# Token-mixing block with grouped top-two expert routing and gated layer embeddings

A Trainium2 kernel in Tile, and a series of changes to it. Each change is traced through the code, then its result is given.

The kernel normalizes 512 tokens, mixes them, adds a projected residual and normalizes again, then routes each token to two of 32 experts. Expert work runs in slots of 128 rows: token rows are gathered from h1d, transposed and multiplied by streamed weights, and the output of a one-hot matmul is added back into tok. The embedding gates are cut into quanta, ten to a ple_unit, which fill pops between expert steps. Two tc.If blocks, second and overflow, handle tokens beyond the fixed capacities and borrow weight buffers as scratch. Tile orders engines and DMAs by tile dependencies, while tags with one or two slots and rotating PSUM banks decide when buffers are reused.

## The inputs

The reference program's inputs, by name, type and shape:

~~~text
x: float32 [1, 512, 1024]
p: float32 [1, 1, 512, 256]
ln_in_g: float32 [1024]
ln_in_b: float32 [1024]
w_in: float32 [1, 1024, 2048]
conv_w: float32 [1, 3, 512]
conv_b: float32 [1, 512]
pool_w: float32 [1, 4, 128, 128]
pool_scale: float32 [1, 512]
w_out: float32 [1, 1024, 1024]
ln1_g: float32 [1, 1024]
ln1_b: float32 [1, 1024]
w_rg: float32 [1, 1024, 4]
b_rg: float32 [1, 4]
w_re: float32 [1, 4, 1024, 8]
b_re: float32 [1, 4, 8]
w_gate: float32 [1, 4, 8, 1024, 256]
w_up: float32 [1, 4, 8, 1024, 256]
w_down: float32 [1, 4, 8, 256, 1024]
w_pg: float32 [1, 1024, 1024]
b_pg: float32 [1, 1024]
w_ple: float32 [1, 256, 1024]
ln2_g: float32 [1, 1024]
ln2_b: float32 [1, 1024]
~~~

## The kernel

This version passes the check below. Parts that the changes do not touch are left out, as marked.

~~~python
import numpy as np
from contextlib import ExitStack
import concourse.bass as bass
import concourse.tile as tile
from concourse import mybir
from concourse.bass import ds
from concourse._compat import with_exitstack
F32 = mybir.dt.float32
F32R = mybir.dt.float32r
BF16 = mybir.dt.bfloat16
F16 = mybir.dt.float16
U32 = mybir.dt.uint32
I32 = mybir.dt.int32
AF = mybir.ActivationFunctionType
OP = mybir.AluOpType
AX = mybir.AxisListType
PSUM = bass.MemoryType.PSUM
DRAM = bass.MemoryType.DRAM
P = 128
T = 512
NC = T // P
D = 1024
KD = D // P
E = 32
EPG = 8
NG = 4
F = 256
CK = 3
WINDOWS = (2, 4, 8, 16)
ALPHA = 2.0 ** 0.25
EPS = 1e-5
NST = 4
SEQ = 'qhpqhpqpppp'
_Q = [tuple((18 + 4 * i + j, 32) for j in range(4)) for i in range(3)]
_H = [((4, 96), (30, 32)), ((5, 96), (31, 32))]
_P = [((6 + 2 * i, 64), (7 + 2 * i, 64)) for i in range(6)]
ORDER_S = [tuple((e, 32) for e in range(NST))] + [{"q": _Q, "h": _H, "p": _P}[k].pop(0) for k in SEQ]
# ... lines 38 to 54 left out
NS = len(SLOTS)
NOV = 8
NL = NS + 1
MORE = NS * P - 32
# ... lines 59 to 66 left out
NPAR = _n
NPA = _c["lb"].stop
ROWS = ("ln_in_g", "ln_in_b", "ln1_g", "ln1_b", "ln2_g", "ln2_b", "b_pg")
BIG = 8192.0
# ... lines 71 to 115 left out
def block_kernel(ctx: ExitStack, tc: tile.TileContext, I, out):
    nc = tc.nc
    V, A, G, PE, SP = nc.vector, nc.scalar, nc.gpsimd, nc.tensor, nc.sync
    const = ctx.enter_context(tc.tile_pool(name="const", bufs=1))
    p1 = ctx.enter_context(tc.tile_pool(name="p1", bufs=1))
    small = ctx.enter_context(tc.tile_pool(name="small", bufs=1))
    ps = ctx.enter_context(tc.tile_pool(name="ps", bufs=1, space=PSUM))
    dram = ctx.enter_context(tc.tile_pool(name="dram", bufs=1, space=DRAM))
# ... lines 124 to 126 left out
    def pst(tag, nm="", shape=(P, 512), dt=F32):
        _pi[0] += 1
        banks[tag].append(banks[tag].pop(0))
        return ps.tile(list(shape), dt, tag=f"b{banks[tag][-1]}", name=f"{tag}{_pi[0]}_{nm}")
    def sm(nm, *shape, dt=F32, tag=None, bufs=1):
        return small.tile([P, *shape], dt, tag=tag or nm, bufs=bufs, name=nm)
    def s32(nm, *shape, dt=F32):
        return small.tile([E, *shape], dt, tag=nm, name=nm)
    def tmp(tag, bufs, shape, nm, dt=F32):
        return p1.tile(shape, dt, tag=tag, bufs=bufs, name=nm)
    par = const.tile([P, NPAR], F32, name="par")
    C = {k: par[:, v] for k, v in _c.items()}
    idn = C["ident"]
    tok = const.tile([P, NC, D], F32, name="tok")
    wrt = const.tile([P, KD, 40], F32, name="wrt")
    ob = const.tile([P, P], BF16, name="ob")
    ub = const.tile([P, P], BF16, name="ub")
    onr = const.tile([P, P], F32R, name="onr")
    onf = onr.bitcast(F32)
    eps_t = const.tile([P, 1], F32, name="eps_t")
    sgn = const.tile([P, 1], F32, name="sgn")
    h1d = dram.tile([1 + T, D], F32, name="h1d")
    SLOT = {}
    def mm3(o, lh, ll, rh, rl, start, stop):
        PE.matmul(o, lh, rh, start=start, stop=False)
        PE.matmul(o, lh, rl, start=False, stop=False)
        PE.matmul(o, ll, rh, start=False, stop=stop)
    stt_, mvt, rst, nmt = {}, {}, {}, {}
    def ln_part(key, src, h, n=2):
        if h == 0:
            stt_[key] = sm(f"st{key}", n, 6, tag=f"st{n}", bufs=4)
        V.bn_stats(stt_[key][:, h, :], src[:, h * (D // n):(h + 1) * (D // n)])
    def ln_var(key):
        mvt[key] = sm(f"mv{key}", 2, tag="mv", bufs=4)
        V.bn_aggr(mvt[key], stt_[key])
        rst[key] = sm(f"rs{key}", 1, tag="rs", bufs=4)
        A.activation(rst[key], mvt[key][:, 1:2], AF.Sqrt, bias=eps_t)
    def ln_rs(key):
        V.reciprocal(rst[key], rst[key])
    def ln_nm(key):
        nmt[key] = sm(f"nm{key}", 1, tag="nm", bufs=4)
        V.tensor_scalar(nmt[key], mvt[key][:, 0:1], rst[key], -1.0, OP.mult, OP.mult)
    def hint(label):
        tc.no_sync_barrier()
        tc.mark_branch_hint_location(label, engines=[mybir.EngineType.PE])
        tc.no_sync_barrier()
    raws, wsp = {}, {}
    def load_raw(n, parts=1):
        raws[n] = tmp(f"raw{n % 2}", 1, [P, 2, D], f"raw_{n}")
        if n < 8:
            src = I["win"][ORDER[n]]
        else:
            src = I["wout"][n - 8].rearrange("p (j k) n -> p j (k n)", j=2)
        for j in range(parts):
            js = slice(j * 2 // parts, (j + 1) * 2 // parts)
            SP.dma_start(raws[n][:, js, :], src[:, js, :])
# ... lines 183 to 194 left out
    def w_high(n, j, copy):
        copy(wsp[n][0][j], raws[n][:, j, :])
    def w_low(n, j, eng, ks=slice(0, D)):
        eng.tensor_sub(wsp[n][1][j][:, ks], raws[n][:, j, ks], wsp[n][0][j][:, ks].bitcast(F32))
    def split(n, js=(0, 1), eng=None):
        if n not in wsp:
            parts(n)
        for j in js:
            w_high(n, j, A.copy)
            w_low(n, j, eng or V)
    ORDER = [4, 2, 0, 6, 7, 5, 3, 1]
# ... lines 206 to 239 left out
    hps = {}
    def norm0(c, eng, hs=(0, 1)):
        for h in hs:
            t = tok[:, c, h * 512:(h + 1) * 512]
            if eng is A:
                A.activation(t, t, AF.Identity, bias=nmt[c], scale=rst[c])
            elif eng is G:
                G.tensor_scalar(t, t, rst[c], nmt[c], OP.mult, OP.add)
            else:
                V.tensor_scalar(t, t, mvt[c][:, 0:1], rst[c], OP.subtract, OP.mult)
    def place0(half, k):
        return PLACE[k] if half == 0 else (k // 2, k % 2)
    PLACE = [(0, 0), (1, 0), (2, 0), (2, 1), (3, 0), (3, 1), (4, 0), (5, 0)]
    def tr0(half, c, ks):
        if half not in hps:
            hps[half] = [pst("t", f"h{half}") for _ in range(4)]
            if half == 0:
                hps[half] += [pst("u", f"h{half}") for _ in range(2)]
        for k in ks:
            b, i = place0(half, k)
            PE.transpose(hps[half][b][:, i * 256 + c * P:i * 256 + (c + 1) * P],
                         tok[:, 2 * half + c, k * P:(k + 1) * P], idn)
# ... lines 262 to 273 left out
    def high0(half, kk):
        sl = slice(half * 256, half * 256 + 256)
        A.copy(hTh2[kk][:, :, sl], fulls[half, kk])
    def low0(half, kk, eng):
        sl = slice(half * 256, half * 256 + 256)
        eng.tensor_sub(hTl2[kk][:, :, sl], fulls[half, kk], hTh2[kk][:, :, sl].bitcast(F32))
# ... lines 280 to 292 left out
    LO, HI = slice(0, 512), slice(512, D)
# ... lines 294 to 365 left out
    yTl = [tmp(f"yl{i}", 1, [P, KD, 256], f"yTl{i}", F32R) for i in range(2)]
    def put_y(k, full):
        for i in range(2):
            f = full[:, i * 256:(i + 1) * 256]
            A.copy(yTh[i][:, k, :], f)
            V.tensor_sub(yTl[i][:, k, :], f, yTh[i][:, k, :].bitcast(F32))
# ... lines 372 to 374 left out
    def pool_w():
        w = poolw.rearrange("p g n -> p (g n)")
        A.copy(pws[0], w)
        V.tensor_sub(pws[1], w, pws[0].bitcast(F32))
# ... lines 379 to 395 left out
    def pool_split(g):
        i, m = 2 * (g % 2), pm[g]
        A.copy(px[:, i, :], m)
        V.tensor_sub(px[:, i + 1, :], m, px[:, i, :].bitcast(F32))
    def pool_b(g):
        o = pst("t", f"pw{g}")
        gs = slice(g * P, (g + 1) * P)
        i = 2 * (g % 2)
        mm3(o, pws[0][:, gs], pws[1][:, gs], px[:, i, :], px[:, i + 1, :], True, True)
        fy.reverse()
        full = fy[0]
        V.tensor_scalar_mul(full, o, C["psc"][:, g:g + 1])
        put_y(4 + g, full)
# ... lines 409 to 432 left out
    def residual0():
# ... lines 434 to 439 left out
        for j in range(2):
            SP.dma_start(bc1[:, j, :], I["rows"][2 + j:3 + j].broadcast_to([P, D]))
        return bc1
    wrg, rbb = const.tile([P, KD, 40], F32, name="wrg"), const.tile([P, 40], F32, name="rbb")
    b1r = {}
    def router_prep(kk):
        for k in range(4 * kk, 4 * kk + 4):
            G.tensor_scalar(wrg[:, k, :], wrt[:, k, :], C["l1g"][:, k:k + 1], 0.0, OP.mult, OP.add)
        b1r[kk] = tmp("full", 2, [P, 4, 40], f"b1r{kk}")
        ks = slice(4 * kk, 4 * kk + 4)
        G.tensor_tensor(b1r[kk], wrt[:, ks, :], C["l1b"][:, ks].unsqueeze(2).broadcast_to([P, 4, 40]), OP.mult)
    def router_bias():
        a, b = b1r[0], b1r[1]
        G.tensor_add(a, a, b)
        G.tensor_add(a[:, 0:2, :], a[:, 0:2, :], a[:, 2:4, :])
        G.tensor_add(a[:, 0, :], a[:, 0, :], a[:, 1, :])
    def router_bias2():
        p = pst("t", "rb")
        PE.matmul(p[:, 0:40], onf, b1r[0][:, 0, :], start=True, stop=True)
        V.tensor_tensor(rbb, p[:, 0:40], C["rb"], OP.add)
    ple = {}
    def ple_bias():
        raw, hi = tmp("vp", 1, [34, 512], "bpgr"), tmp("pm", 1, [34, 512], "bpgh", F32R)
        r = tmp("rw", 1, [P, 512], "bpg", F32R)
        bm = ple["bm"] = sm("bm", 2, dt=F32R)
        G.memset(r.bitcast(F32), 0.0)
        for h in range(2):
            hs = slice(32 * h, 32 * h + 2)
            b, bh, one2 = raw[hs, :], hi[hs, :], idn[hs, 32 * h + 1:32 * h + 2]
            SP.dma_start(b, I["rows"][6:7, h * 512:(h + 1) * 512].broadcast_to([2, 512]))
            G.tensor_add(bm[:, h:h + 1], idn[:, 32 * h:32 * h + 1], idn[:, 32 * h + 1:32 * h + 2])
            G.tensor_scalar(sgn[hs, :], one2, -2.0, 1.0, OP.mult, OP.add)
            G.tensor_copy(bh, b)
            G.tensor_scalar(b, b, one2, 0.0, OP.mult, OP.add)
            G.tensor_scalar(bh.bitcast(F32), bh.bitcast(F32), sgn[hs, :], 0.0, OP.mult, OP.add)
            G.tensor_add(r[hs, :], b, bh.bitcast(F32))
        ple["b"] = r
    def ple_loads():
        ple["pT"] = [tmp(("vp", "pm")[k], 1, [P, T], f"pT{k}") for k in range(2)]
        for k in range(2):
            SP.dma_start(ple["pT"][k], I["pT"][:, k, :])
    def ple_loads2(j):
        ple["w", j] = tmp("sp", 2, [P, 2, 256], f"wple{j}")
        SP.dma_start(ple["w", j], I["wple"][j])
    pend = []
    for n in range(8):
        b = ORDER[n]
        for j in range(2):
            if n == 1:
# ... lines 489 to 536 left out
    W = {}
    regs = {}
    clk, ready = {"pe": 0.0, "dma": -2.0}, {}
    def pump(n=99, eng=SP):
        while pieces and n and len(free) + 90 * (pieces[0][0] == "rest") > keep[0]:
            n -= 1
# ... lines 543 to 548 left out
            if kind == "rest":
                SP.dma_start(W["x", r, j][0][:, 1024:], I["wx"][ds(regs[r], 1), j, :, 1024:].rearrange("o p n -> p (o n)"))
                ready["x", r, j] = clk["dma"] + 2.0
                continue
            tag = free.pop(0)
            w = tmp(tag, 1, [P, 2048], f"w_{kind}{r}_{j}")
            if kind == "pg":
                eng.dma_start(w, I["wpg"][r])
            elif r < NST:
                eng.dma_start(w, I["wx"][r, j])
            else:
                if r not in regs or eng is not SP:
                    reg = eng.value_load(regs["eid"][r:r + 1, 0:1], min_val=0, max_val=E - 1)
                    if eng is SP:
                        regs[r] = reg
                else:
# ... lines 565 to 571 left out
    def done(*keys):
        for k in keys:
            tag = W.pop(k)[1]
            if tag is None:
                continue
            if tag == "bc" and len(pieces) < 26:
                bc2.append(tmp("bc", 1, [P, 2, D], "bc2"))
            elif k[0] == "x" and k[2] == YK and not ytags:
                ytags.append(tag)
            else:
                free.append(tag)
        pump()
    lrow = {}
    def last_load():
        for i, tag in enumerate(("vp", "pm", "sp", "sp")):
            lrow[i] = tmp(tag, 2 if tag == "sp" else 1, [1, 512], f"row2{i}")
            G.dma_start(lrow[i], I["rows"][4 + i // 2:5 + i // 2, (i % 2) * 512:(i % 2) * 512 + 512])
    def last_rows():
        assert bc2
        for i in range(4):
            G.partition_broadcast(bc2[0][:, i // 2, (i % 2) * 512:(i % 2) * 512 + 512], lrow[i])
    h1T = tmp("h1T", 1, [P, KD, T], "h1T")
    korder = [0, 1, 4, 5, 6, 7, 2, 3]
    def wout(c, j, mid=None):
        o = pst("u", f"o{c}{j}")
        h, l = wsp[8 + j]
        i, cs = c // 2, slice((c % 2) * P, (c % 2 + 1) * P)
        for n, k in enumerate(korder):
            if mid and n == 2:
# ... lines 601 to 604 left out
        def add():
            V.tensor_add(tok[:, c, js], tok[:, c, js], o[:, 0:256])
            ln_part(f"1{c}", tok[:, c, :], j, 4)
        return add
    def ln1(c):
        key = f"1{c}"
        ln_var(key)
        ln_rs(key)
        for h in range(2):
            hs = slice(h * 512, (h + 1) * 512)
            V.tensor_scalar(tok[:, c, hs], tok[:, c, hs], mvt[key][:, 0:1], rst[key], OP.subtract, OP.mult)
    xnT = {}
    def tr1(c):
        for kk in range(2):
            pt = pst("t", f"tr{c}{kk}")
            for k in range(4):
                PE.transpose(pt[:, k * P:(k + 1) * P], tok[:, c, (4 * kk + k) * P:(4 * kk + k + 1) * P], idn)
            xnT[c, kk] = fy[kk].rearrange("p (k t) -> p k t", t=P)
            (V.tensor_copy if kk == 1 and c < 3 else A.copy)(xnT[c, kk], pt.rearrange("p (k t) -> p k t", t=P))
    def h1t(c):
        for k in range(KD):
            A.activation(h1T[:, k, c * P:(c + 1) * P], xnT[c, k // 4][:, k % 4, :], AF.Identity,
                         bias=C["l1b"][:, k:k + 1], scale=C["l1g"][:, k:k + 1])
    def affine1(c, eng=G):
        G.tensor_mul(tok[:, c, :], tok[:, c, :], bc1[:, 0, :])
        G.tensor_add(tok[:, c, :], tok[:, c, :], bc1[:, 1, :])
        eng.dma_start(h1d[1 + c * P:1 + (c + 1) * P, :], tok[:, c, :])
    def scale1(c):
        G.tensor_scalar(tok[:, c, :], tok[:, c, :], ALPHA, 0.0, OP.mult, OP.add)
    L = sm("L", NC, 40)
# ... lines 635 to 638 left out
    def router(c):
        rps[c] = pst("t", f"lg{c}")
        for k in range(KD):
            PE.matmul(rps[c][:, 0:40], xnT[c, k // 4][:, k % 4, :], wrg[:, k, :], start=(k == 0), stop=(k == KD - 1))
    def route(c):
        V.tensor_tensor(L[:, c, :], rps[c][:, 0:40], rbb, OP.add)
        ig, ie = sm("ig", 8, dt=U32), sm("ie", EPG, dt=U32)
        og, sel, es, oe = sm("og", NG), sm("sel", NG, EPG), sm("es", EPG), sm("oe", 2, EPG)
        V.max(mg[:, c, :], L[:, c, 0:8])
        V.max_index(ig, mg[:, c, :], L[:, c, 0:8])
        V.tensor_tensor(og, C["iota"][:, 0:NG], ig[:, 0:1].broadcast_to([P, NG]), OP.is_equal)
        ogb = og.unsqueeze(2).broadcast_to([P, NG, EPG])
        V.tensor_tensor(sel, L[:, c, 8:].rearrange("p (g e) -> p g e", g=NG), ogb, OP.mult)
        V.tensor_reduce(es, sel.rearrange("p g e -> p e g"), AX.X, OP.add)
        V.max(me[:, c, :], es)
        V.max_index(ie, me[:, c, :], es)
        V.tensor_tensor(oe, C["iota"][:, 0:EPG].unsqueeze(1).broadcast_to([P, 2, EPG]),
                        ie[:, 0:2].unsqueeze(2).broadcast_to([P, 2, EPG]), OP.is_equal)
        V.tensor_tensor(A12[:, :, c, :].rearrange("p i (g e) -> p i g e", g=NG),
                        ogb.unsqueeze(1).broadcast_to([P, 2, NG, EPG]),
                        oe.unsqueeze(2).broadcast_to([P, 2, NG, EPG]), OP.mult)
        V.tensor_tensor(Ab[:, c, :], A12[:, 0, c, :], A12[:, 1, c, :], OP.add)
    quanta, hold, sgp = [], [], {}
    def ple_unit(j, c):
        cs, js = slice(c * P, (c + 1) * P), slice(j * 256, (j + 1) * 256)
        st = {}
        def emb(k):
            if k == 0:
                st["z"] = pst("u" if j == 0 and c >= 2 else "q", f"pg{j}{c}")
                if c % 2 == 0:
                    sgp[j] = tmp("ct", 2, [P, 2, 256], f"sgp{j}{c}")
                st["s"] = sgp[j][:, c % 2, :]
            PE.matmul(st["z"][:, 256:512], ple["pT"][k][:, cs], ple["w", j][:, k, :], start=(k == 0), stop=(k == 1))
            if k == 1 and c == NC - 1 and j < 2:
                ple_loads2(j + 2)
                clk["dma"] = max(clk["dma"], clk["pe"] + 1.5) + 0.73
                ready["w", j + 2] = clk["dma"] + WLAG
        def gate(k):
            g = st["z"][:, 0:256]
            PE.matmul(g, h1T[:, k, cs], W["pg", j, 0][0][:, k * 256:(k + 1) * 256], start=(k == 0), stop=False)
            if k < KD - 1:
                return
            PE.matmul(g, ple["bm"][:, j // 2:j // 2 + 1].broadcast_to([P, P]), ple["b"][:, (j % 2) * 256:(j % 2 + 1) * 256],
                      start=False, stop=True)
            A.activation(st["s"], g, AF.Sigmoid)
            def add():
                V.tensor_mul(st["s"], st["z"][:, 256:512], st["s"])
                G.tensor_add(tok[:, c, js], tok[:, c, js], st["s"])
            if hold:
                hold.append(add)
            else:
                add()
            if c == NC - 1:
                done(("pg", j, 0))
        quanta.extend([(j, lambda k=k: emb(k)) for k in range(2)] + [(j, lambda k=k: gate(k)) for k in range(KD)])
    def there():
        if not quanta:
            return False
        j = quanta[0][0]
        return j == 0 or (("pg", j, 0) in W and max(ready["pg", j, 0], ready.get(("w", j), 0)) < clk["pe"])
    def fill(n):
        while n > 0 and quanta and (n > 500 or there()):
            quanta.pop(0)[1]()
            clk["pe"] += 0.43
            n -= 1
    def fill_until(*keys):
        t, n = max(ready[k] for k in keys), 0
        while there() and clk["pe"] + 0.43 * LEAN < t and n < MAXF:
            fill(1)
            n += 1
        clk["pe"] = max(clk["pe"], t)
# ... lines 710 to 753 left out
    for j in range(4):
        for c in range(NC):
            ple_unit(j, c)
    fill(FILL[0])
    tr1(3)
    h1t(3)
    affine1(3, A)
    free.append("bc")
    pump(PUMPS[1], A)
    fill(FILL[1])
    router(3)
    free.append("mx")
    fill(FILL[2])
    route(3)
    e64 = sm("e64", NST, tag="og")
    G.tensor_scalar(e64, C["iota"][:, 0:NST], 32.0, 64.0, OP.mult, OP.add)
    cnp = pst("t", "cnt")
    for c in range(NC):
        PE.matmul(cnp[0:E, 0:E], ob[:, 0:E], Ab[:, c, :], start=(c == 0), stop=(c == NC - 1))
    for c in range(NC):
        PE.matmul(cnp[0:E, E:E + 1], Ab[:, c, :], ob[:, 0:1], start=(c == 0), stop=(c == NC - 1))
    kr, kc, cnt = s32("kr", E), s32("kc", 1), s32("cnt", 1)
    V.scalar_tensor_tensor(kr, cnp[0:E, 0:E], 64.0, C["keyrow"][0:E, :], OP.mult, OP.add)
    V.scalar_tensor_tensor(kc, cnp[0:E, E:E + 1], 64.0, C["keycol"][0:E, :], OP.mult, OP.add)
    cmp = s32("cmp", E, dt=BF16)
    V.tensor_scalar(cmp, kr, kc, None, OP.is_lt)
    V.tensor_copy(cnt, cnp[0:E, E:E + 1])
    rkp = pst("t", "rank")
# ... lines 782 to 784 left out
    et, ef = s32("et", E), s32("ef", 1)
    V.tensor_tensor(et, roT, C["iota"][0:E, 0:E], OP.mult)
    V.tensor_reduce(ef, et, AX.X, OP.add)
    fill(FILL[3])
    enp = pst("t", "ends")
    PE.matmul(enp[:, 0:E], endr, roT, start=True, stop=True)
    ends = sm("ends", E)
    V.tensor_copy(ends, enp[:, 0:E])
    pos = pst("t", "pos")
    pos3 = pos[:, 0:NC * E].rearrange("p (c e) -> p c e", e=E)
    for c in range(NC):
        for c2 in range(c + 1):
            PE.matmul(pos3[:, c, :], ob if c2 < c else ub, Ab[:, c2, :], start=(c2 == 0), stop=False)
        PE.matmul(pos3[:, c, :], g0r, roT, start=False, stop=True)
    fill(FILL[4])
    def bcE(a):
        return a.unsqueeze(1).broadcast_to([P, NC, E])
    gp = sm("gp", NC, E)
    V.tensor_tensor(gp, pos3, bcE(ends), OP.is_ge)
    V.scalar_tensor_tensor(gp, gp, BIG, pos3, OP.mult, OP.add)
    g4, g5 = gp[:, :, 0:NST], sm("g5", NC, NST, tag="oe")
    V.tensor_tensor(g5, pos3[:, :, 0:NST], e64.unsqueeze(1).broadcast_to([P, NC, NST]), OP.is_ge)
    V.scalar_tensor_tensor(g5, g5, BIG, pos3[:, :, 0:NST], OP.mult, OP.add)
    V.scalar_tensor_tensor(g4, g5, float(MORE), g4, OP.add, OP.min)
    gq = sm("gq", 2 * NC, E)
    def lists(gp, iotas, ns, nm, oq):
        V.tensor_tensor(gq.rearrange("p (i c) e -> p i c e", i=2), A12,
                        gp.unsqueeze(1).broadcast_to([P, 2, NC, E]), OP.mult)
        gi, si = sm("gi", 2 * NC, 1, dt=I32), sm("si", 2 * NC, 1, dt=I32)
        with nc.allow_low_precision(reason="whole numbers"):
            V.tensor_reduce(gi, gq, AX.X, OP.add)
        V.tensor_scalar(si, gi, 7, None, OP.arith_shift_right)
        gm = sm("gm", 2 * NC, 1, dt=I32)
        V.tensor_scalar(gm, gi, 127, None, OP.bitwise_and)
        osl = sm("osl", 2 * NC, ns, dt=F16, tag="osl")
        V.tensor_tensor(osl, iotas.unsqueeze(1).broadcast_to([P, 2 * NC, ns]),
                        si.broadcast_to([P, 2 * NC, ns]), OP.is_equal)
        r = sm("r0", 2, NC, ns, dt=F16)
        G.tensor_tensor(r, osl.rearrange("p (i c) s -> p i c s", i=2),
                        C["tok1"].unsqueeze(1).unsqueeze(3).broadcast_to([P, 2, NC, ns]), OP.mult)
        oq = oq.rearrange("p (a q) -> p a q", q=P)
        V.tensor_tensor(oq, C["iota"][:, 0:P].unsqueeze(1).broadcast_to([P, 2 * NC, P]),
                        gm.broadcast_to([P, 2 * NC, P]), OP.is_equal)
        tp = pst("t", f"tab{nm}")
        for a in range(2 * NC):
            PE.matmul(tp[:, 0:ns], oq[:, a, :], r[:, a // NC, a % NC, :], start=(a == 0), stop=(a == 2 * NC - 1))
        idx, tkf, non = sm("idx" + nm, ns, dt=I32), sm("tkf" + nm, ns), sm("non", ns)
        V.tensor_scalar(non, tp[:, 0:ns], 0.0, BIG, OP.is_equal, OP.mult)
        V.tensor_tensor(idx, tp[:, 0:ns], non, OP.add)
        V.tensor_scalar(tkf, tp[:, 0:ns], -1.0, None, OP.add)
        return oq, osl, idx, tkf
    def slot_weights(oq, osl, ns, nm, ob_):
        tp = pst("t", f"wt{nm}")
        ob_ = ob_.rearrange("p (a q) -> p a q", q=P)
        V.tensor_copy(ob_, oq)
        for j in range(3):
            r3 = sm(f"r3{j}", 2 * NC, ns, dt=BF16, tag=f"r{(j + 1) % 3}")
            V.tensor_tensor(r3, osl, wparts[j].rearrange("p i c -> p (i c)").unsqueeze(2).broadcast_to(
                [P, 2 * NC, ns]), OP.mult)
            for a in range(2 * NC):
                PE.matmul(tp[:, 0:ns], ob_[:, a, :], r3[:, a, :], start=(j == 0 and a == 0),
                          stop=(j == 2 and a == 2 * NC - 1))
        wsl = sm("wsl" + nm, ns)
        V.tensor_copy(wsl, tp[:, 0:ns])
        return wsl
    xgs, xTs, gps, ohs, acts, aTs, ys = {}, {}, {}, {}, {}, {}, {}
    def gather(s, idx, i, dst=None):
        xgs[s] = xrow[s % 2] if dst is None else dst
        clk["dma"] += 1.46
        G.indirect_dma_start(out=xgs[s], out_offset=None, in_=h1d,
                             in_offset=bass.IndirectOffsetOnAxis(ap=idx[:, i:i + 1], axis=0),
                             bounds_check=T, oob_is_err=False)
    def xtr(s, dst=None):
        xTs[s] = tmp("x2", 1, [P, KD, P], f"xT{s}") if dst is None else dst
        for kk in range(2):
            pt = pst("t", f"xt{s}{kk}")
            for k in range(4):
                PE.transpose(pt[:, k * P:(k + 1) * P], xgs[s][:, (4 * kk + k) * P:(4 * kk + k + 1) * P], idn)
            A.copy(xTs[s][:, 4 * kk:4 * kk + 4, :], pt.rearrange("p (k t) -> p k t", t=P))
    def gate_up(s, lanes, kh, mid=None):
        if kh == 0:
            gps[s] = pst("g", f"gu{s}")
        g = gps[s]
        for k in range(4 * kh, 4 * kh + 4):
            if mid and k % 4 == 2:
                mid()
            for q, m, r in lanes:
                PE.matmul(g[q:q + m, :], xTs[s][:, k, q:q + m],
                          W["x", r, kh][0][:, (k % 4) * 512:(k % 4 + 1) * 512],
                          start=(k == 0), stop=(k == KD - 1), tile_position=(0, q))
        clk["pe"] += 3.45
        done(*[("x", r, kh) for r in dict.fromkeys(r for _, _, r in lanes)])
    def act(s, wsl, tkf, i, oh=None, sa=None):
        g = gps[s]
        sa = tmp("ct", 2, [P, 2, F], f"sa{s}") if sa is None else sa
        A.activation(sa[:, 0, :], g[:, 0:F], AF.Sigmoid)
        if s == NS - 1:
            ln_pool(1, 512, D)
        V.tensor_mul(sa[:, 0, :], g[:, 0:F], sa[:, 0, :])
        V.scalar_tensor_tensor(sa[:, 1, :], g[:, F:2 * F], wsl[:, i:i + 1], sa[:, 0, :], OP.mult, OP.mult)
        acts[s] = sa
        if s == NS - 1:
            return
        ohs[s] = tmp("cv", 2, [P, T], f"oh{s}", F32R) if oh is None else oh
        V.tensor_scalar(ohs[s], C["iota"], tkf[:, i:i + 1], None, OP.is_equal)
    def atr(s, dst=None):
        pt = pst("t", f"at{s}")
        for c in range(2):
            PE.transpose(pt[:, c * P:(c + 1) * P], acts[s][:, 1, c * P:(c + 1) * P], idn)
        aTs[s] = tmp("full", 2, [P, 2, P], f"aT{s}") if dst is None else dst
        A.copy(aTs[s], pt[:, 0:2 * P].rearrange("p (c t) -> p c t", t=P))
    def down(s, lanes, y2=None):
        if s == NS - 1:
            y2 = ys[s] = tmp("x2", 1, [P, 2, 512], f"y{s}")
        else:
            if y2 is None:
                y2 = tmp(ytags[0], 1, [P, 2, D], f"y{s}", F32R)
                ys[s] = yh, yl = y2[:, 0, :], y2[:, 1, :]
            else:
                ys[s] = yh, yl = y2, None
        yp = [pst("gt"[h] if s == NS - 1 else "u", f"y{s}{h}") for h in range(2)]
        for c, h in ((0, 0), (0, 1), (1, 0), (1, 1)) if s == NS - 1 else ((0, 0), (1, 0), (0, 1), (1, 1)):
            hs = slice(h * 512, (h + 1) * 512)
            for q, m, r in lanes:
                PE.matmul(yp[h][q:q + m, :], aTs[s][:, c, q:q + m],
                          W["x", r, 2][0][:, c * D + h * 512:c * D + (h + 1) * 512],
                          start=(c == 0), stop=(c == 1), tile_position=(0, q))
            if c == 0:
                continue
            if s == NS - 1:
                A.copy(y2[:, h, :], yp[h])
                continue
            A.copy(yh[:, hs], yp[h])
            if yl is not None:
                V.tensor_sub(yl[:, hs], yp[h], yh[:, hs].bitcast(F32))
        clk["pe"] += 3.6
        done(*[("x", r, 2) for r in dict.fromkeys(r for _, _, r in lanes)])
    def scatter(s, cs=range(NC), mid=None, hs=(0, 1)):
        yh, yl = ys[s]
        for c in cs:
            for h in hs:
                if mid and h:
                    mid()
                w = slice(h * 512, (h + 1) * 512)
                o = pst("u", f"sc{s}{c}{h}")
                PE.matmul(o, ohs[s][:, c * P:(c + 1) * P], yh[:, w], start=True, stop=yl is None)
                if yl is not None:
                    PE.matmul(o, ohs[s][:, c * P:(c + 1) * P], yl[:, w], start=False, stop=True)
                V.tensor_add(tok[:, c, w], tok[:, c, w], o)
            clk["pe"] += 0.88
# ... lines 935 to 970 left out
    mo, nsec_t = small.tile([NST, 1], BF16, tag="ig", name="mo"), small.tile([1, 1], I32, tag="ie", name="nsec")
# ... lines 972 to 974 left out
    V.tensor_copy(nsec_t, nsp[0:1, 0:1])
    nsec = nc.values_load(nsec_t[0:1, 0:1], min_val=0, max_val=NST)
    hint("second")
    xtr(0)
    gather(2, idx, 2)
    wsl = slot_weights(oq, osl, NL, "m", tmp("cv", 2, [P, T], "oqb").bitcast(BF16))
    for add in hold[1:]:
        add()
# ... lines 983 to 986 left out
    nov_t = small.tile([1, 1], I32, tag="nov", name="nov")
    def units():
        capp, capb = pst("t", "cap"), s32("capb", 1, dt=BF16)
        V.tensor_copy(capb, C["capcol"][0:E, :])
        PE.matmul(capp[0:E, 0:1], roT, capb, start=True, stop=True)
        V.tensor_tensor(ov, cnt, capp[0:E, 0:1], OP.subtract)
        V.tensor_scalar(ui, ov, 0.0, 31.0, OP.max, OP.add)
        V.tensor_scalar(ui, ui, 5, None, OP.arith_shift_right)
        V.tensor_copy(u, ui)
    def units_sum():
        nvp = pst("t", "nov")
        PE.matmul(nvp[0:1, 0:1], u, ob[0:E, 0:1], start=True, stop=True)
        V.tensor_copy(nov_t, nvp[0:1, 0:1])
    def reload(spare):
        for k in spare:
            _, r, i = k
            reg = regs[r] if r in regs else SP.value_load(regs["eid"][r:r + 1, 0:1], min_val=0, max_val=E - 1)
            SP.dma_start(W[k][0], I["wx"][ds(reg, 1), i, :, :].rearrange("o p n -> p (o n)"))
    def second(spare):
        kept = dict(clk)
        with tc.If(nsec > 0, label="second"):
            a, b = [W[k][0] for k in spare]
            lanes = [(q, m, ("b", r)) for q, m, r in SLOTS[0]]
            for _, _, r in SLOTS[0]:
                for i in range(3):
                    W["x", ("b", r), i] = (W["x", r, i][0], None)
            gather(NS, idx, NS, a[:, 0:D])
            xtr(NS, a[:, D:2 * D].rearrange("p (k t) -> p k t", t=P))
            for kh in range(2):
                gate_up(NS, lanes, kh)
            act(NS, wsl, tkf, NS, b[:, D:D + T], b[:, D + T:].rearrange("p (c n) -> p c n", c=2))
            atr(NS, a[:, 0:2 * P].rearrange("p (c t) -> p c t", c=2))
            down(NS, lanes, b[:, 0:D])
            scatter(NS)
            reload(spare)
        clk.update(kept)
    def overflow(nov, spare):
        kept = dict(clk)
        with tc.If(nov > 0, label="over"):
            place = [W[k][0] for k in spare]
            ocp, orp, eop = pst("t", "offc"), pst("t", "offr"), pst("u", "eov")
            scr, rest, xgo = place[4], place[5], place[6][:, 0:D]
            oho, yo = rest[:, 0:T], rest[:, T:T + D]
            wf, wi = rest[:, T + D:T + D + E], rest[:, T + D + E:T + D + 4 * E].bitcast(I32)
            fa, fb = scr[:, 0:512], scr[0:E, 512:640].bitcast(BF16)
            base, go = fa[:, 0:E], fa[:, P:P + NC * E].rearrange("p (c e) -> p c e", e=E)
            ur, om, om2 = fb[:, 0:P], fb[:, P:P + E], fb[:, P + E:P + 2 * E]
# ... lines 1034 to 1036 left out
            V.tensor_tensor(offe, off, u, OP.add)
            V.tensor_scalar(om, C["iota"][0:E, 0:E], off, None, OP.is_ge)
            V.tensor_scalar(om2, C["iota"][0:E, 0:E], offe, None, OP.is_lt)
            V.tensor_tensor(om, om, om2, OP.mult)
            V.tensor_copy(ur, C["ecol"][0:E, :].broadcast_to([E, P]))
            PE.matmul(eop[:, 0:E], ur, om, start=True, stop=True)
            V.tensor_scalar(wf, eop[:, 0:E], 3.0 * P, C["tok1"][:, 0:1], OP.mult, OP.add)
            for i in range(3):
                V.tensor_scalar(wi[:, i * E:(i + 1) * E], wf, i * P - 1.0, None, OP.add)
            V.tensor_copy(ur, u.broadcast_to([E, P]))
            PE.matmul(orp[:, 0:E], ur, ub[0:E, 0:E], start=True, stop=True)
            V.scalar_tensor_tensor(base, orp[:, 0:E], 32.0, ends, OP.mult, OP.subtract)
            V.tensor_scalar(base[:, 0:NST], base[:, 0:NST], -32.0, None, OP.add)
            V.tensor_scalar(go, gp, BIG, 2.0 * BIG, OP.is_lt, OP.mult)
            V.tensor_tensor(go, go, gp, OP.add)
            V.tensor_tensor(go, go, bcE(base), OP.add)
            V.tensor_scalar(go, go, -BIG, None, OP.add)
            oqo, oslo, idxo, tkfo = lists(go, C["iota"][:, 0:NOV], NOV, "o", scr[:, 1024:1536].bitcast(F16))
            wslo = slot_weights(oqo, oslo, NOV, "o", scr[:, 1536:2048].bitcast(BF16))
            def quad(j):
                s = NL + j
                lanes = [(32 * l, 32, ("v", j, l)) for l in range(4)]
                def load(i):
                    for l in range(4):
                        k = i * E + 4 * j + l
                        G.indirect_dma_start(out=place[l], out_offset=None, in_=I["wx"].rearrange("e i p n -> (e i p) n"),
                                             in_offset=bass.IndirectOffsetOnAxis(ap=wi[:, k:k + 1], axis=0),
                                             bounds_check=3 * E * P - 1, oob_is_err=False)
                        W["x", ("v", j, l), i] = (place[l], None)
                gather(s, idxo, j, xgo)
                xtr(s, scr[:, 0:D].rearrange("p (k t) -> p k t", t=P))
                for kh in range(2):
                    load(kh)
                    gate_up(s, lanes, kh)
                act(s, wslo, tkfo, j, oho, scr[:, D:D + 512].rearrange("p (c n) -> p c n", c=2))
                atr(s, scr[:, D + 512:D + 768].rearrange("p (c t) -> p c t", c=2))
                load(2)
                down(s, lanes, yo)
                scatter(s)
                if j + 1 < NOV:
                    with tc.If(nov > 4 * (j + 1)):
                        quad(j + 1)
            quad(0)
            reload(spare)
        clk.update(kept)
    tsp, sel, zr = {}, {}, []
    def split_tok(c, eng):
        hs, ls = tsp["h"][:, c, :], tsp["l", c // 2][:, c % 2, :]
        A.copy(hs, tok[:, c, :])
        eng.tensor_sub(ls, tok[:, c, :], hs.bitcast(F32))
        tsp[c] = (hs, ls)
    def token_column(*tag):
        t = tmp(*tag, [P, P], "tkc")
        V.tensor_copy(t, tkf[:, NS - 1:NS].broadcast_to([P, P]))
        return t
    def token_row(t):
        pt = pst("t", "tkr")[:, 0:P]
        PE.transpose(pt, t, idn)
        return pt
    def selectors(pt):
# ... lines 1097 to 1101 left out
        for i, k in enumerate((s - 2, s - 1, "own")):
            sel[k] = sr[:, NC + i, :]
            V.tensor_scalar(sel[k], pt, tkf[:, (s - 2 + i):(s - 1 + i)], None, OP.is_equal)
        sf = sel["own"] = sel["own"].bitcast(F32)
        dn_, to, to3 = sm("drop", 2), sm("to", 1, dt=I32), sm("to3", 1, dt=I32)
        drop, neg = dn_[:, 0:1], dn_[:, 1:2]
        tu = tmp("ct", 2, [P, P], "tu")
        V.tensor_tensor(tu, sf, C["utri"], OP.mult)
        V.tensor_reduce(drop, tu, AX.X, OP.add)
        V.tensor_scalar(neg, tkf[:, s:s + 1], 0.0, None, OP.is_lt)
        V.tensor_tensor(drop, drop, neg, OP.add)
        V.tensor_scalar(drop, drop, 1.0, BIG, OP.min, OP.mult)
        V.tensor_tensor(to, drop, tkf[:, s:s + 1], OP.add)
        sel["to"] = to
# ... lines 1116 to 1118 left out
        sel["to3"] = to3
    def take(key, rows, start=False):
        for h in range(2):
            for i in range(2):
                PE.matmul(zr[h], sel[key], rows[i][:, h * 512:(h + 1) * 512], start=start and i == 0, stop=False)
    def take_own(h):
        PE.matmul(zr[h], sel["own"], ys[NS - 1][:, h, :], start=False, stop=True)
    def ln_dve(c):
        key = f"2{c}"
        for h in range(2):
            ln_part(key, tok[:, c, :], h)
        mvt[key] = sm(f"mv{key}", 2, tag="mv", bufs=4)
        V.bn_aggr(mvt[key], stt_[key])
        nmt[key] = None
    def ln_sqrt(c):
        key = f"2{c}"
        rst[key] = sm(f"rs{key}", 1, tag="rs", bufs=4)
        A.activation(rst[key], mvt[key][:, 1:2], AF.Sqrt, bias=eps_t)
    def ln_pool(c, lo, hi):
        key = f"2{c}"
        if nmt[key] is None:
            ln_nm(key)
        nm = nmt[key]
        for a in range(lo, hi, 512):
            b = min(a + 512, hi)
            t = tok[:, c, a:b]
            A.activation(t, t, AF.Identity, bias=nm, scale=rst[key])
            G.tensor_mul(t, t, bc2[0][:, 0, a:b])
        t = tok[:, c, lo:hi]
        G.tensor_add(t, t, bc2[0][:, 1, lo:hi])
    def affine_a(c, lo=0, hi=D):
        t = tok[:, c, lo:hi]
        V.scalar_tensor_tensor(t, t, mvt[f"2{c}"][:, 0:1], bc2[0][:, 0, lo:hi], OP.subtract, OP.mult)
    def affine_b(c, lo=0, hi=D):
        t = tok[:, c, lo:hi]
        V.scalar_tensor_tensor(t, t, rst[f"2{c}"], bc2[0][:, 1, lo:hi], OP.mult, OP.add)
    stores = []
    def store(c, lo=0, hi=D):
        stores.append(SP.dma_start(out[c * P:(c + 1) * P, lo:hi], tok[:, c, lo:hi]))
    def put(to, rows):
        return G.indirect_dma_start(out=out, out_offset=bass.IndirectOffsetOnAxis(ap=to[:, 0:1], axis=0),
                                    in_=rows, in_offset=None, bounds_check=T - 1, oob_is_err=False)
    def last_slot(lanes):
# ... lines 1162 to 1164 left out
        def first():
            scatter(p, (0,))
            ln_dve(0)
            ln_sqrt(0)
            scatter(p, (1,))
            ln_rs("20")
            ln_pool(0, 0, D)
            store(0)
# ... lines 1173 to 1214 left out
        V.scalar_tensor_tensor(row, row, rst[key], bc2[0][:, 1, :], OP.mult, OP.add)
        tc.declare_no_dep(put(sel["to"], row).ins, s3.ins, reason="disjoint rows")
    held, keep[0] = keep[0], 99
    second([k for k in W if k[0] == "x" and k[1] >= NST][-2:])
    keep[0] = held
    gate_up(0, SLOTS[0], 0)
# ... lines 1221 to 1223 left out
    for s in range(NS):
# ... lines 1225 to 1232 left out
        if s == OVS:
            held, keep[0] = keep[0], 99
            mine = {r for _, _, r in lanes}
            overflow(nov, [k for k in W if k[0] == "x" and k[1] >= NST and k[1] not in mine][-7:])
            keep[0] = held
        if s == NS - 2:
            zr.extend(pst("q", f"zr{h}") for h in range(2))
            for c in range(NC):
                take(c, tsp[c], c == 0)
            free += [tsp["tag", i] for i in range(2)]
            pump()
            last_rows()
        if end:
            assert not pieces
            keep[0] = 0
            last_slot(lanes)
            break
        if s:
            fill_until(*[("x", r, 0) for r in rs])
            if s == NS - 4:
                t = token_column("cv", 2)
            gate_up(s, lanes, 0)
            if s == NS - 4:
                t = token_row(t)
            scatter(s - 1, (0, 1))
            if s == NS - 4:
                selectors(t)
                keep[0] = 2
            if s == NS - 3:
                tsp["h"] = tmp("h1T", 1, [P, NC, D], "tokh", F32R)
                for i in range(2):
                    tsp["tag", i] = free.pop(0)
                    tsp["l", i] = tmp(tsp["tag", i], 1, [P, 2, D], f"tokl{i}", F32R)
# ... lines 1266 to 1269 left out
            gate_up(s, lanes, 1)
        act(s, wsl, tkf, s)
        xtr(s + 1)
        if s + 3 < NS:
# ... lines 1274 to 1276 left out
        else:
            fill(FILL0)
        atr(s)
        clk["pe"] += 1.2
        if s:
# ... lines 1282 to 1293 left out
        fill_until(*[("x", r, 2) for r in rs])
        if s == NS - 2:
            take(s - 1, ys[s - 1])
        down(s, lanes)
KEEP = {NS - 4: 3}
MIDF = 4
LNP = 512
WLAG = 2.0
HALVES = (0, 1, 2)
PG_AFTER = (1, 4, 6)
WARM = 56
PUMPS = (4, 2, 1)
FILL = (3, 2, 6, 0, 9, 10)
FILL0 = 4
OVS = 3
PA = 2
PGS = 0
YK = 1
FILLB = 0
FILLC = 4
FILLS = [2] * 13
LEAN = 1.0
MAXF = 10
def kernel(**inputs):
    import concourse.bacc as _bacc
# ... lines 1319 to 1321 left out
    I = {k[:-3]: nc.dram_tensor(k, v.shape, mybir.dt.from_np(v.dtype), kind="ExternalInput").ap()
         for k, v in arrays.items()}
    out = nc.dram_tensor("out_dram", (T, D), F32, kind="ExternalOutput").ap()
# ... lines 1325 to 1329 left out
~~~

## The check

Each version is built for the chip and then run in the instruction-level simulator with its race detector on. The run must end, and the outputs must be finite and agree with the reference within bounds. A version can fail by a data race (a PSUM bank conflict among them), a semaphore race, a deadlock, NaN or inf, wrong values, a read of memory that it has not written, or a refusal by the build. The simulator fills memory that was never written with NaN and refuses most reads of bytes that still belong to an earlier tile. Tile gives a tile its slot at its first write; tiles of one tag take their slots in the order in which the code first writes them, while other ready work may be reordered; a deadlock over slots is found when the kernel is built.

## Change 1, to the kernel above

~~~diff
--- before.py
+++ after.py
@@ -585,7 +585,7 @@
     def last_load():
         for i, tag in enumerate(("vp", "pm", "sp", "sp")):
             lrow[i] = tmp(tag, 2 if tag == "sp" else 1, [1, 512], f"row2{i}")
-            G.dma_start(lrow[i], I["rows"][4 + i // 2:5 + i // 2, (i % 2) * 512:(i % 2) * 512 + 512])
+            SP.dma_start(lrow[i], I["rows"][4 + i // 2:5 + i // 2, (i % 2) * 512:(i % 2) * 512 + 512])
     def last_rows():
         assert bc2
         for i in range(4):
@@ -1250,7 +1250,7 @@
         if s:
             fill_until(*[("x", r, 0) for r in rs])
             if s == NS - 4:
-                t = token_column("cv", 2)
+                t = token_column("rw", 1)
             gate_up(s, lanes, 0)
             if s == NS - 4:
                 t = token_row(t)
@@ -1303,7 +1303,7 @@
 PG_AFTER = (1, 4, 6)
 WARM = 56
 PUMPS = (4, 2, 1)
-FILL = (3, 2, 6, 0, 9, 10)
+FILL = (3, 2, 6, 0, 9, 12)
 FILL0 = 4
 OVS = 3
 PA = 2
~~~

The change puts token_column's tile in tag rw, raises the last FILL entry from 10 to 12, and issues last_load's DMAs from SP. Two things are to be checked: whether the PSUM bank of a ple_unit left unfinished by fill(FILL[5]) is not needed by a later pst before its gate ends, and whether all reads of ple["b"] precede tkc's first write in rw.

Quanta are popped in order, ten to a unit: two `emb`, then eight `gate`. The FILL entries now sum to 3 + 2 + 6 + 0 + 9 + 12 = 32, and `there()` is true for j = 0. Three units are complete; the fourth, j = 0 and c = 3, has run only its two `emb` steps. Its `st["z"]` comes from `"u" if j == 0 and c >= 2`, a bank with one slot, and `add` reads it last, after `gate(7)`.

`second` contains no `fill`, so the eight gates stand behind its `tc.If`. Its body takes two u tiles in `down` and eight in `scatter(NS)`. `pst` rotates, and the Trainium skill's PSUM page gives eight banks, so an `o` of `scatter` comes to z's bank. The block waits for the bank, the bank for `gate(7)`, and the gates for the block. The circle is closed.

In `rw`, tkc adds a second wait, on the gates of all 16 units that read `ple["b"]`. It stands in the slot loop, behind `second`, so the block is met first.

Verdict: it deadlocks.

Result: the version deadlocked.

~~~text
DeadlockException: Deadlock detected!
Tile u80_sc1200_2167 (needed by I-2090, BassTileConditionalBlock from kernel.py::1007) is waiting for a slot of tag 'b2' of pool 'ps' (bufs=1); all of that tag's slots are held by u69_pg03_2001.
If the tiles on a line above must be live at the same time, raise bufs= for their tag or give some of them another tag.
  line 1325, in kernel: with tile.TileContext(nc) as tc:
~~~

## Change 2, to the kernel above

~~~diff
--- before.py
+++ after.py
@@ -585,7 +585,7 @@
     def last_load():
         for i, tag in enumerate(("vp", "pm", "sp", "sp")):
             lrow[i] = tmp(tag, 2 if tag == "sp" else 1, [1, 512], f"row2{i}")
-            G.dma_start(lrow[i], I["rows"][4 + i // 2:5 + i // 2, (i % 2) * 512:(i % 2) * 512 + 512])
+            SP.dma_start(lrow[i], I["rows"][4 + i // 2:5 + i // 2, (i % 2) * 512:(i % 2) * 512 + 512])
     def last_rows():
         assert bc2
         for i in range(4):
@@ -1014,8 +1014,8 @@
             xtr(NS, a[:, D:2 * D].rearrange("p (k t) -> p k t", t=P))
             for kh in range(2):
                 gate_up(NS, lanes, kh)
-            act(NS, wsl, tkf, NS, b[:, D:D + T], b[:, D + T:].rearrange("p (c n) -> p c n", c=2))
-            atr(NS, a[:, 0:2 * P].rearrange("p (c t) -> p c t", c=2))
+            act(NS, wsl, tkf, NS, b[:, D:D + T])
+            atr(NS)
             down(NS, lanes, b[:, 0:D])
             scatter(NS)
             reload(spare)
~~~

The change makes second's act and atr allocate sa and aT from tags ct and full instead of views of a and b, and issues last_load's DMAs from SP. Two things are to be checked: whether no SP load queued behind the lrow loads feeds the last readers of vp, pm and sp, and whether second gets a ct slot without waiting on an sgp pair that is finished after it.

`lrow` takes `vp` and `pm` from pT and `sp` from the wple tiles; the last readers of these are `emb` matmuls. A tile gets its slot at its first write, so an lrow load is placed only once those matmuls are placed. Each of them is placed only after what it waits for, which includes its own loads and the pg weights whose gates free its z bank. Those of these loads that SP issues stand ahead of the lrow loads in the code, since `fill(999)` comes ahead of `last_load()`. The loads are plain row copies, which the Trainium skill's DMA page allows from SP.

`ct` has two slots. Quanta are popped in order, so the gates of one sgp pair have run before the next is opened, and `for add in hold[1:]:` flushes the held adds ahead of `second`. At most one pair is open across the block, holding one slot. `second` calls `act` once, so its single sa takes the other slot. `full` is needed once too: `router_bias2` ends b1r, and aT of slot 0 is written later. Both tiles have the shapes that `atr` and `down` read.

Verdict: it passes the check.

Result: the version passed the check.

## Change 3, to the kernel above

~~~diff
--- before.py
+++ after.py
@@ -585,7 +585,7 @@
     def last_load():
         for i, tag in enumerate(("vp", "pm", "sp", "sp")):
             lrow[i] = tmp(tag, 2 if tag == "sp" else 1, [1, 512], f"row2{i}")
-            G.dma_start(lrow[i], I["rows"][4 + i // 2:5 + i // 2, (i % 2) * 512:(i % 2) * 512 + 512])
+            SP.dma_start(lrow[i], I["rows"][4 + i // 2:5 + i // 2, (i % 2) * 512:(i % 2) * 512 + 512])
     def last_rows():
         assert bc2
         for i in range(4):
@@ -891,7 +891,7 @@
         pt = pst("t", f"at{s}")
         for c in range(2):
             PE.transpose(pt[:, c * P:(c + 1) * P], acts[s][:, 1, c * P:(c + 1) * P], idn)
-        aTs[s] = tmp("full", 2, [P, 2, P], f"aT{s}") if dst is None else dst
+        aTs[s] = tmp("full", 2, [P, 2, P], f"aT{s}")
         A.copy(aTs[s], pt[:, 0:2 * P].rearrange("p (c t) -> p c t", t=P))
     def down(s, lanes, y2=None):
         if s == NS - 1:
~~~

The change makes atr ignore dst and always allocate aT from tag full, in second and quad too, and issues last_load's DMAs from SP. Two things are to be checked: whether both full slots are free of tiles still to be read when second and the nested quads first write aT, and whether the lrow loads on SP cannot wait on work that needs a later SP load.

`full` has two slots. b1r[1] ends at `router_bias` and b1r[0] at `router_bias2`, whose rbb is read by `route(3)` ahead of `second`. `second` writes one aT, and `down(NS, lanes, b[:, 0:D])` reads it inside the same block. In the slot loop `atr(s)` and `down(s, lanes)` share an iteration, so at `if s == OVS:`, slot 3, the aT tiles of slots 0 to 2 have been read and that of slot 3 is unwritten. Both slots are free for `overflow`.

Inside it each quad runs `atr`, `load(2)`, `down` and `scatter`, and only then opens the nested `tc.If`. Eight aT tiles pass through two slots, and none is still to be read when the next block starts. The layout stays [P, 2, P].

The lrow loads replace pT and wple tiles that `emb` matmuls read. Their slots exist only after those matmuls are placed, and these follow the SP loads that feed them. Nothing upstream of a release stands behind lrow on SP, since `fill(999)` comes ahead of `last_load()` in the code, and Tile makes `last_rows` wait for the loaded rows.

Verdict: it passes the check.

Result: the version passed the check.

## Change 4, on top of change 2

~~~diff
--- before.py
+++ after.py
@@ -874,9 +874,9 @@
                           start=(k == 0), stop=(k == KD - 1), tile_position=(0, q))
         clk["pe"] += 3.45
         done(*[("x", r, kh) for r in dict.fromkeys(r for _, _, r in lanes)])
-    def act(s, wsl, tkf, i, oh=None, sa=None):
+    def act(s, wsl, tkf, i, oh=None):
         g = gps[s]
-        sa = tmp("ct", 2, [P, 2, F], f"sa{s}") if sa is None else sa
+        sa = tmp("ct", 2, [P, 2, F], f"sa{s}")
         A.activation(sa[:, 0, :], g[:, 0:F], AF.Sigmoid)
         if s == NS - 1:
             ln_pool(1, 512, D)
@@ -887,11 +887,11 @@
             return
         ohs[s] = tmp("cv", 2, [P, T], f"oh{s}", F32R) if oh is None else oh
         V.tensor_scalar(ohs[s], C["iota"], tkf[:, i:i + 1], None, OP.is_equal)
-    def atr(s, dst=None):
+    def atr(s):
         pt = pst("t", f"at{s}")
         for c in range(2):
             PE.transpose(pt[:, c * P:(c + 1) * P], acts[s][:, 1, c * P:(c + 1) * P], idn)
-        aTs[s] = tmp("full", 2, [P, 2, P], f"aT{s}") if dst is None else dst
+        aTs[s] = tmp("full", 2, [P, 2, P], f"aT{s}")
         A.copy(aTs[s], pt[:, 0:2 * P].rearrange("p (c t) -> p c t", t=P))
     def down(s, lanes, y2=None):
         if s == NS - 1:
@@ -1068,8 +1068,8 @@
                 for kh in range(2):
                     load(kh)
                     gate_up(s, lanes, kh)
-                act(s, wslo, tkfo, j, oho, scr[:, D:D + 512].rearrange("p (c n) -> p c n", c=2))
-                atr(s, scr[:, D + 512:D + 768].rearrange("p (c t) -> p c t", c=2))
+                act(s, wslo, tkfo, j, oho)
+                atr(s)
                 load(2)
                 down(s, lanes, yo)
                 scatter(s)
@@ -1250,7 +1250,7 @@
         if s:
             fill_until(*[("x", r, 0) for r in rs])
             if s == NS - 4:
-                t = token_column("cv", 2)
+                t = token_column("rw", 1)
             gate_up(s, lanes, 0)
             if s == NS - 4:
                 t = token_row(t)
@@ -1303,7 +1303,7 @@
 PG_AFTER = (1, 4, 6)
 WARM = 56
 PUMPS = (4, 2, 1)
-FILL = (3, 2, 6, 0, 9, 10)
+FILL = (3, 2, 6, 0, 9, 12)
 FILL0 = 4
 OVS = 3
 PA = 2
~~~

The change drops act's sa and atr's dst, so quad also uses ct and full, moves token_column to rw, and raises the last FILL entry to 12. Two things are to be checked: whether all gate reads of ple["b"] precede tkc's first write in rw, and whether the sgp and z of a unit open after fill(FILL[5]) leave second and overflow the ct slots and banks they need.

`ple["b"]` owns the single `rw` slot and is read at `gate(7)` by all 16 units, while tkc is first written in the slot loop at `if s == NS - 4:`. That puts a wait on all those units there, but `second` stands earlier in the code.

FILL now sums to 3 + 2 + 6 + 0 + 9 + 12 = 32 quanta, ten to a unit, so the unit j = 0, c = 3 has run its two `emb` steps and none of its eight gates. The sgp pair opened at c = 2 holds one `ct` slot, and the one sa of `second` fits the other. z holds a one-slot u bank until `add` reads it after `gate(7)`.

`second` takes two u tiles in `down` and eight in `scatter(NS)`, rotating through at most eight banks, so an `o` of `scatter` needs z's bank. The block waits for z, z for the gates, and the gates for `fill` calls behind the block. The nested quads also push eight sa tiles through two `ct` slots that sgp shares, but `overflow` comes later, at `OVS`.

Verdict: it deadlocks.

Result: the version deadlocked.

~~~text
DeadlockException: Deadlock detected!
Tile u80_sc1200_2169 (needed by I-2090, BassTileConditionalBlock from kernel.py::1007) is waiting for a slot of tag 'b2' of pool 'ps' (bufs=1); all of that tag's slots are held by u69_pg03_2001.
If the tiles on a line above must be live at the same time, raise bufs= for their tag or give some of them another tag.
  line 1325, in kernel: with tile.TileContext(nc) as tc:
~~~
